# A change to a kernel

A Trainium2 kernel in raw Bass. Each change is traced through the code before it is run; then its result is given, and at the end why.

## The inputs

From the reference program:

~~~python
D_MODEL = 1024
BATCH = 1
SEQ = 1024
DEPTH = 2
N_EVEN = (DEPTH + 1) // 2
N_ODD = DEPTH // 2
MLA_HEADS = 8
MLA_NOPE = 64
MLA_ROPE = 32
MLA_V = 64
MLA_Q_RANK = 256
MLA_KV_RANK = 128
MLA_COLS = MLA_Q_RANK + MLA_KV_RANK + MLA_ROPE
MLA_SCALE = (MLA_NOPE + MLA_ROPE) ** -0.5
Q_BLOCK = 128
GDN_HEADS = 8
GDN_DK = 64
GDN_DV = 64
GDN_CONV = 4
GDN_CHUNK = 64
GDN_QKV = GDN_HEADS * (2 * GDN_DK + GDN_DV)
GDN_COLS = GDN_QKV + 2 * GDN_HEADS + GDN_HEADS * GDN_DV
HY_IN = MLA_COLS + GDN_COLS
HY_MIX = MLA_HEADS * MLA_V + GDN_HEADS * GDN_DV
RET_HEADS = 8
RET_DK = D_MODEL // RET_HEADS
RET_DV = 2 * D_MODEL // RET_HEADS
RET_CHUNK = 128
RET_IN = RET_HEADS * (2 * RET_DK + 2 * RET_DV)
RET_MIX = RET_HEADS * RET_DV
N_GROUPS = 4
EXPERTS_PER_GROUP = 8
N_EXPERTS = N_GROUPS * EXPERTS_PER_GROUP
TOP_K_IN_GROUP = 2
EXPERT_FF = 512
MOE_BLOCK = 128
ROPE_BASE = 10000.0
LN_EPS = 1e-5
RMS_EPS = 1e-6
DEEPNORM_ALPHA = (2.0 * DEPTH) ** 0.25
N_MOD = 6
~~~

The reference program's inputs, by name, type and shape:

~~~text
x: float32 [1, 1024, 1024]
c: float32 [1, 1024]
positions: int32 [1, 1024]
ada_w: float32 [2, 1024, 6144]
ada_b: float32 [2, 6144]
ln_mix_g: float32 [2, 1024]
ln_mix_b: float32 [2, 1024]
ln_ffn_g: float32 [2, 1024]
ln_ffn_b: float32 [2, 1024]
hy_w_in: float32 [1, 1024, 2480]
mla_q_norm: float32 [1, 256]
mla_w_uq: float32 [1, 256, 768]
mla_kv_norm: float32 [1, 128]
mla_w_ukv: float32 [1, 128, 1024]
gdn_conv_w: float32 [1, 4, 1536]
gdn_a_log: float32 [1, 8]
gdn_dt_bias: float32 [1, 8]
gdn_norm: float32 [1, 64]
hy_w_out: float32 [1, 1024, 1024]
ret_w_in: float32 [1, 1024, 6144]
ret_gn_g: float32 [1, 2048]
ret_gn_b: float32 [1, 2048]
ret_w_out: float32 [1, 2048, 1024]
moe_w_group: float32 [2, 1024, 4]
moe_b_group: float32 [2, 4]
moe_w_expert: float32 [2, 1024, 32]
moe_b_expert: float32 [2, 32]
moe_w_gate: float32 [2, 32, 1024, 512]
moe_w_up: float32 [2, 32, 1024, 512]
moe_w_down: float32 [2, 32, 512, 1024]
~~~

## The kernel

This version passes the check below. Parts that the changes do not touch are left out, as marked.

~~~python
import math
from contextlib import ExitStack
import numpy as np
import concourse.bass as bass
from concourse import mybir
from concourse.alu_op_type import AluOpType as ALU
P = 128
D = 1024
T = 1024
NT = T // P
KD = D // P
DEPTH = 2
NMOD = 6
ALPHA = (2.0 * DEPTH) ** 0.25
LN_EPS = 1e-5
RMS_EPS = 1e-6
NEG = -1.0e30
HEADS = 8
# ... lines 19 to 21 left out
MLA_SCALE = QD ** -0.5
GD = 64
# ... lines 24 to 27 left out
RDK, RDV = 128, 256
RET_MIX = HEADS * RDV
NG, EPG = 4, 8
NE = NG * EPG
# ... lines 32 to 34 left out
QUAD = 4
NFREQ = RDK // 2
NVEC = DEPTH * NMOD
FIRST = 2
# ... lines 39 to 52 left out
class Program:
    def __init__(self, nc, io):
        self.nc, self.io = nc, io
        self.keep = ExitStack()
    def sb(self, ctx, name, shape, dt=F32):
        return ctx.enter_context(self.nc.sbuf_tensor(name, shape, dt))
    def ps(self, ctx, name, shape, dt=F32):
        return ctx.enter_context(self.nc.psum_tensor(name, shape, dt))
    def sems(self, ctx, tag, *names):
        got = [self.nc.alloc_semaphore(f"{tag}_{n}") for n in names]
        def release():
            self.nc.clear_and_free_semaphores(got)
            self.nc.all_engine_barrier()
        ctx.callback(release)
        return got
def ada_panel(io, v, kk):
    layer, m = v // NMOD, v % NMOD
    return io["ada_w"][layer, kk * P:(kk + 1) * P, m * D:(m + 1) * D]
def constants(g, x):
    nc, io = g.nc, g.io
    k = g.keep
    g.ident = g.sb(k, "ident", [P, P])
    g.ones = g.sb(k, "ones", [P, P])
    g.upto = g.sb(k, "upto", [P, P])
    g.before = g.sb(k, "before", [P, P])
# ... lines 78 to 81 left out
    g.cols = g.sb(k, "cols", [P, P])
    g.convw = g.sb(k, "convw", [P, CONV, CT])
    g.mod = g.sb(k, "mod", [P, DEPTH, NMOD, KD])
# ... lines 85 to 87 left out
    with ExitStack() as ctx:
        rows = g.sb(ctx, "rows", [P, P])
# ... lines 90 to 104 left out
        w_in = g.sems(ctx, "c", *[f"w_in{i}" for i in range(FIRST * KD)])
        block = ctx.enter_context(nc.Block())
        @block.sync
        def _(sp):
            sp.dma_start(rows[NV:NV + KD, :], io["c"].rearrange("b (k p) -> (b k) p", p=P)).then_inc(vec_in, 16)
            sp.dma_start(rows[0:NV, :], io["ada_b"].rearrange("l (n p) -> (l n) p", p=P)).then_inc(vec_in, 16)
            sp.dma_start(rows[NV + KD:NV + KD + 2, :],
                         io["mla_q_norm"].rearrange("a (k p) -> (a k) p", p=P)).then_inc(vec_in, 16)
            sp.dma_start(rows[NV + KD + 2:NV + KD + 3, :], io["mla_kv_norm"]).then_inc(vec_in, 16)
            sp.dma_start(crow[:, :], io["gdn_conv_w"].rearrange("a j (m p) -> (a j m) p", p=P)).then_inc(vec_in, 16)
            for kk in range(KD):
                for v in range(FIRST):
                    sp.dma_start(wada[:, v, kk, :], ada_panel(io, v, kk)).then_inc(w_in[v * KD + kk], 16)
            for t in range(NT):
                sp.dma_start(g.xin[:, t, :], x[t * P:(t + 1) * P, :]).then_inc(g.x_in, 16)
# ... lines 120 to 205 left out
        def _(act):
            act.wait_ge(colsok, 1)
            act.activation(g.cact[:, :], g.cols[:, NV:NV + KD], ACT.Silu).then_inc(cactok, 1)
            for n, table in enumerate((g.sin, g.cos)):
                act.wait_ge(rope_arg, n + 1)
                act.activation(table[:, :, :], table[:, :, :], ACT.Sin).then_inc(ropes, 1)
    g.qnorm = g.cols[:, NV + KD:NV + KD + 2]
    g.kvnorm = g.cols[:, NV + KD + 2:NV + KD + 3]
def modulate(g, tag, x_dram, layer, which):
    nc = g.nc
    loaded = x_dram is None
    NB = NT if loaded else 4
    with ExitStack() as ctx:
# ... lines 219 to 222 left out
        block = ctx.enter_context(nc.Block())
        shift, scale = g.mod[:, layer, 3 * which, :], g.mod[:, layer, 3 * which + 1, :]
        @block.sync
        def _(sp):
            for t in range(0 if loaded else NT):
                if t >= 4:
                    sp.wait_ge(turned, 2 * (t - 4) + 2)
                sp.dma_start(xin[:, t % 4, :], x_dram[t * P:(t + 1) * P, :]).then_inc(x_in[t % 4], 16)
# ... lines 231 to 246 left out
        def take(eng, half, out):
            for t in range(NT):
                n = 2 * t + half
                eng.wait_ge(turned, n + 1)
                for j in range(4):
                    kk = 4 * half + j
                    dst, src = g.hT[:, kk, t * P:(t + 1) * P], pt[n % 4][:, j * P:(j + 1) * P]
                    if half == 0:
                        ins = eng.activation(dst, src, ACT.Identity, bias=shift[:, kk:kk + 1],
                                             scale=scale[:, kk:kk + 1])
# ... lines 257 to 261 left out
        def _(act):
            take(nc.scalar, 0, outs[0])
        @block.vector
        def _(dve):
            take(nc.vector, 1, outs[1])
def bc(ap, shape):
    return ap.to_broadcast(list(shape))
class GatedDelta:
    def __init__(self, g, ctx):
        sb = lambda name, shape: g.sb(ctx, "gd_" + name, shape)
# ... lines 272 to 279 left out
def gdn_convolve(g, o, d):
    nc, io = g.nc, g.io
    w_dram = io["hy_w_in"][0].rearrange("(k p) n -> p k n", p=P)
    H = HEADS
    NQK = 2 * H * GD // P
    with ExitStack() as ctx:
# ... lines 286 to 288 left out
        rn = [g.sb(ctx, f"gc_rn{u}", [P, T]) for u in range(2)]
# ... lines 290 to 296 left out
        rows = g.sb(ctx, "gc_rows", [NT * H, P])
# ... lines 298 to 306 left out
        w_in = g.sems(ctx, "gc", "w_in0", "w_in1")
        block = ctx.enter_context(nc.Block())
# ... lines 309 to 328 left out
        def _(pool):
            pool.memset(eps[:, :], RMS_EPS)
            pool.memset(pair[:, :], 0.0).then_inc(made, 1)
            pool.wait_ge(made, 1)
            for i in range(2):
                pool.memset(pair[64 * i:64 * i + 64, 64 * i:64 * i + 64], 1.0).then_inc(made, 1)
                pool.wait_ge(made, 2 + i)
            pool.wait_ge(made, 3)
            pool.memset(blank[:, :], 0.0).then_inc(blanked, 1)
            pool.wait_ge(vec_in, 48)
            for t in range(NT):
                gt = o.gate[:, t, :].rearrange("p (h d) -> p h d", d=GD)
                pool.tensor_tensor(gt, gt, bc(onorm[:, :].unsqueeze(1), [P, H, GD]), ALU.mult).then_inc(gained, 1)
# ... lines 342 to 462 left out
def hybrid_inputs(g, o):
    nc, io = g.nc, g.io
# ... lines 465 to 470 left out
    with ExitStack() as ctx:
# ... lines 472 to 493 left out
        b_in, = g.sems(ctx, "hi", "b_in")
        ada_in = g.sems(ctx, "hi", *[f"ada_in{i}" for i in range(KD)])
        block = ctx.enter_context(nc.Block())
        GROUPS = [(part, half) for half in range(2) for part in range(3)]
        @block.sync
        def _(sp):
            sp.dma_start(wa[:, :, 0:MLA_COLS], w_dram[:, :, 0:MLA_COLS]).then_inc(w_in, 16)
            sp.dma_start(wa[:, :, MLA_COLS:NA], w_dram[:, :, ab0:gate0]).then_inc(w_in, 16)
            sp.dma_start(wg[:, :, :], w_dram[:, :, gate0:HY_IN]).then_inc(gate_w_in, 16)
            for layer in range(DEPTH):
                sp.dma_start(ffn_b[2 * layer:2 * layer + 2, :],
                             io["ada_b"][layer:layer + 1, 3 * D:5 * D].rearrange("a (m n) -> (a m) n", m=2)).then_inc(b_in, 16)
            sp.dma_start(wq[:, :, :], io["mla_w_uq"][0].rearrange("(k p) n -> p k n", p=P)).then_inc(w2_in, 16)
            sp.dma_start(wv[:, :, :], io["mla_w_ukv"][0].rearrange("p (h n) -> p h n", h=HEADS)).then_inc(w2_in, 16)
            for v in range(FIRST, NVEC):
                for kk in range(KD):
                    if v > FIRST:
                        sp.wait_ge(added, (v - FIRST - 1) * KD + kk + 1)
                    sp.dma_start(o.mixT[:, kk, :], ada_panel(io, v, kk)).then_inc(ada_in[kk], 16)
# ... lines 513 to 586 left out
        def _(act):
# ... lines 588 to 601 left out
            for n, (part, half) in enumerate(GROUPS):
                act.wait_ge(latTd, n + 1)
                gain = g.qnorm[:, part:part + 1] if part < 2 else g.kvnorm
                act.activation(latT[:, part, half * 512:(half + 1) * 512], pa[n % 2][:, :], ACT.Copy,
                               scale=gain).then_inc(latTok, 1)
# ... lines 607 to 676 left out
def attention(g, o):
    nc, io = g.nc, g.io
    NB = T // P
# ... lines 680 to 683 left out
    with ExitStack() as ctx:
# ... lines 685 to 698 left out
        (w_in, krok, staged, kd, qd, kok, qok, scored, maxed, probs, turned, pTok, pv, topd, invd, normed, oTd, oTok) = g.sems(
            ctx, "at", "w_in", "krok", "staged", "kd", "qd", "kok", "qok", "scored", "maxed", "probs", "turned", "pTok",
            "pv", "topd", "invd", "normed", "oTd", "oTok")
        block = ctx.enter_context(nc.Block())
        PAIR = HEADS // 2
        @block.sync
        def _(sp):
            sp.dma_start(wk_all[:, :, :], io["mla_w_ukv"][0].rearrange("p (h n) -> p h n", h=HEADS)[:, :, 0:NOPE])\
                .then_inc(w_in, 16)
        @block.gpsimd
        def _(pool):
            pool.wait_ge(w_in, 16)
            with pool.Fori(0, PAIR) as m:
                for u in range(2):
                    pool.wait_ge(kd, m * 2)
                    pool.wait_ge(qd, m * 2)
                    qp = o.q[:, :, :, :].rearrange("p t (m u) d -> p t m u d", u=2)
                    wp = wk_all[:, :, :].rearrange("p (m u) d -> p m u d", u=2)
                    pool.tensor_copy(qs[u][:, :, :], qp[:, :, bass.ds(m, 1), u, :].rearrange("p t a d -> p t (a d)"))\
                        .then_inc(staged, 1)
                    pool.tensor_copy(wk[u][:, :], wp[:, bass.ds(m, 1), u, :].rearrange("p a d -> p (a d)"))\
                        .then_inc(staged, 1)
        @block.tensor
        def _(pe):
            def scores(m, n):
# ... lines 724 to 726 left out
                end = (i + 1) * P
# ... lines 728 to 775 left out
        def _(act):
            for u in range(2):
                act.copy(kT[u][NOPE:QD, :], o.krT[:, :]).then_inc(krok, 1)
            with act.Fori(0, PAIR) as m:
                for u in range(2):
                    act.wait_ge(kd, m * 2 + (u + 1))
                    act.copy(kT[u][0:NOPE, :], sc[0][0:NOPE, :]).then_inc(kok, 1)
                for n, (u, i) in enumerate(ITEMS):
                    act.wait_ge(maxed, m * NI + n + 1)
                    act.wait_ge(turned, m * NH + (upto_item[n - 2] if n >= 2 else 0))
                    act.activation(p[n % 2][:, 0:(i + 1) * P], sc[n % 2][:, 0:(i + 1) * P], ACT.Exp,
                                   bias=nmax[:, n:n + 1], scale=MLA_SCALE, accum_out=tot[:, n:n + 1]).then_inc(probs, 1)
                act.wait_ge(oTd, m + 1)
                act.copy(o.mixT[:, bass.ds(m, 1), :].rearrange("p a t -> p (a t)"), sc[0][:, :]).then_inc(oTok, 1)
# ... lines 790 to 820 left out
def delta_rule(g, o, d):
    nc = g.nc
    H, C, B = HEADS, P, 16
    W = H * GD
    with ExitStack() as ctx:
        sb = lambda name, shape, dt=F32: g.sb(ctx, "dr_" + name, shape, dt)
# ... lines 827 to 848 left out
        S = dict(zip(names, g.sems(ctx, "dr", *names)))
        grow_in, h_in, low_out, u_in, inv_out, inv_in = (
            g.sems(ctx, "dr", f"{n}0", f"{n}1") for n in ("grow_in", "h_in", "low_out", "u_in", "inv_out", "inv_in"))
        block = ctx.enter_context(nc.Block())
# ... lines 853 to 927 left out
        def _(pool):
# ... lines 929 to 980 left out
            def gated(c):
                pool.wait_ge(S["yd"], 2 * c + 2)
                gate = o.gate[:, c, :].rearrange("p (h d) -> p h d", d=GD)
# ... lines 984 to 997 left out
        def _(pe):
# ... lines 999 to 1059 left out
            def solved_values(r):
                wait("xd", 2 * r + 2)
                wait("s12d", r + 1)
                for h in range(H):
                    for i in range(2):
                        q = slice(64 * i, 64 * i + 64)
                        mm = pe.matmul(bank[7][q, h * GD:(h + 1) * GD], SF[r % 2][:, h, q], x[:, h, :], start=True, stop=True,
                                       skip_group_check=True)
# ... lines 1068 to 1299 left out
        self.gate = g.sb(ctx, "gdn_gate", [P, NT, HEADS * GD])
# ... lines 1301 to 1305 left out
class ResidualNorm:
    NZ, NX = 5, 4
    def __init__(self, g, ctx, tag, x_dram, out_dram, layer, gate, gain, bias):
        self.g, self.x_dram, self.out_dram = g, x_dram, out_dram
        self.gain_row, self.bias_row = gain, bias
        self.gate = g.mod[:, layer, gate, :]
        sb = lambda name, shape: g.sb(ctx, f"{tag}_{name}", shape)
        self.gate_b = sb("gate_b", [P, D])
        self.gain_b = sb("gain_b", [P, D])
        self.bias_b = sb("bias_b", [P, D])
        self.diag = sb("diag", [P, KD, P])
        self.x = [sb(f"x{i}", [P, D]) for i in range(self.NX)]
        self.z = [sb(f"z{i}", [P, D]) for i in range(self.NZ)]
        self.stats = sb("stats", [P, NT, 2, 6])
        self.mv = sb("mv", [P, NT, 2])
        self.rstd = sb("rstd", [P, NT])
        self.nmr = sb("nmr", [P, NT])
        names = "rows diagd gated gatec zmul zsum stat moments rooted rstdd nmrd normed gained done stored".split()
        self.S = dict(zip(names, g.sems(ctx, tag, *names)))
        self.x_in = g.sems(ctx, tag, *[f"x_in{i}" for i in range(self.NX)])
    def load_rows(self, sp):
        sp.dma_start(self.gain_b[:, :], self.gain_row.partition_broadcast(P)).then_inc(self.S["rows"], 16)
        sp.dma_start(self.bias_b[:, :], self.bias_row.partition_broadcast(P)).then_inc(self.S["rows"], 16)
    def load_x(self, sp, t):
        if t >= self.NX:
            sp.wait_ge(self.S["zsum"], t - self.NX + 1)
        sp.dma_start(self.x[t % self.NX][:, :], self.x_dram[t * P:(t + 1) * P, :])\
            .then_inc(self.x_in[t % self.NX], 16)
    def store(self, sp, t):
        sp.wait_ge(self.S["done"], t + 1)
        sp.dma_start(self.out_dram[t * P:(t + 1) * P, :], self.z[t % self.NZ][:, :]).then_inc(self.S["stored"], 16)
# ... lines 1337 to 1345 left out
    def gate_diag(self, dve):
        for kk in range(KD):
            dve.tensor_scalar(self.diag[:, kk, :], self.g.ident[:, :], self.gate[:, kk:kk + 1], None, ALU.mult)\
                .then_inc(self.S["diagd"], 1)
    def gate_rows(self, pe, banks):
        pe.wait_ge(self.S["diagd"], KD)
        for half in range(2):
            mm = pe.matmul(banks[:, half * 512:(half + 1) * 512], self.g.ones[:, :],
                           self.diag[:, 4 * half:4 * half + 4, :], start=True, stop=True)
        mm.then_inc(self.S["gated"], 1)
    def gate_copy(self, act, banks):
        act.wait_ge(self.S["gated"], 1)
        act.copy(self.gate_b[:, :], banks[:, :]).then_inc(self.S["gatec"], 1)
    def vector(self, dve, ready, y):
        for t in range(NT + 2):
            if t < NT:
                dve.wait_ge(ready, t + 1)
                self.sum_and_moments(dve, t, y[t % len(y)][:, :])
            if 0 <= t - 1 < NT:
                self.inverse_root(dve, t - 1)
            if 0 <= t - 2 < NT:
                self.apply_gain(dve, t - 2)
    def sum_and_moments(self, dve, t, y):
        S, z = self.S, self.z[t % self.NZ]
# ... lines 1370 to 1373 left out
        dve.tensor_tensor(z[:, :], y, self.gate_b[:, :], ALU.mult).then_inc(S["zmul"], 1)
# ... lines 1375 to 1379 left out
        for half in range(2):
# ... lines 1381 to 1384 left out
        dve.tensor_scalar(self.rstd[:, t:t + 1], self.mv[:, t, 1:2], LN_EPS, None, ALU.add).then_inc(S["moments"], 1)
    def inverse_root(self, dve, t):
        S, r = self.S, self.rstd[:, t:t + 1]
# ... lines 1388 to 1393 left out
        S, z = self.S, self.z[t % self.NZ]
# ... lines 1395 to 1397 left out
        dve.tensor_tensor(z[:, :], z[:, :], self.gain_b[:, :], ALU.mult).then_inc(S["gained"], 1)
    def scalar(self, act):
        S = self.S
        for t in range(NT + 1):
            if t < NT:
                act.wait_ge(S["moments"], 2 * t + 2)
                act.activation(self.rstd[:, t:t + 1], self.rstd[:, t:t + 1], ACT.Sqrt).then_inc(S["rooted"], 1)
            if t >= 1:
                p, z = t - 1, self.z[(t - 1) % self.NZ]
                act.wait_ge(S["nmrd"], p + 1)
                act.activation(z[:, :], z[:, :], ACT.Identity, bias=self.nmr[:, p:p + 1],
                               scale=self.rstd[:, p:p + 1]).then_inc(S["normed"], 1)
    def pool(self, pool, t):
        S, z = self.S, self.z[t % self.NZ]
        if t == 0:
            pool.wait_ge(S["rows"], 32)
        pool.wait_ge(S["gained"], t + 1)
        pool.tensor_tensor(z[:, :], z[:, :], self.bias_b[:, :], ALU.add).then_inc(S["done"], 1)
def mix_out(g, tag, mixT, nk, w, x_dram, out_dram, layer):
    nc, io = g.nc, g.io
    with ExitStack() as ctx:
        rn = ResidualNorm(g, ctx, tag, x_dram, out_dram, layer, 2, io["ln_mix_g"][layer], io["ln_mix_b"][layer])
        ws = g.sb(ctx, f"{tag}_w", [P, nk, D])
        py = [g.ps(ctx, f"{tag}_py{i}", [P, D]) for i in range(3)]
        proj, = g.sems(ctx, tag, "proj")
        w_in = g.sems(ctx, tag, *[f"w_in{i}" for i in range(nk // 4)])
        block = ctx.enter_context(nc.Block())
        wr = w.rearrange("(k p) n -> p k n", p=P)
        @block.sync
        def _(sp):
            for c in range(nk // 4):
                sp.dma_start(ws[:, 4 * c:4 * c + 4, :], wr[:, 4 * c:4 * c + 4, :]).then_inc(w_in[c], 16)
            rn.traffic(sp)
        @block.tensor
        def _(pe):
            rn.gate_rows(pe, py[2])
            for t in range(NT):
                if t == 2:
                    pe.wait_ge(rn.S["gatec"], 1)
                if t >= 3:
                    pe.wait_ge(rn.S["zmul"], t - 2)
                for kk in range(nk):
                    for half in range(2):
                        if t == 0 and half == 0 and kk % 4 == 0:
                            pe.wait_ge(w_in[kk // 4], 16)
                        mm = pe.matmul(py[t % 3][:, half * 512:(half + 1) * 512], mixT[:, kk, t * P:(t + 1) * P],
                                       ws[:, kk, half * 512:(half + 1) * 512], start=(kk == 0), stop=(kk == nk - 1))
                mm.then_inc(proj, 1)
        @block.vector
        def _(dve):
            rn.gate_diag(dve)
            rn.vector(dve, proj, py)
        @block.scalar
        def _(act):
            rn.gate_copy(act, py[2])
            rn.scalar(act)
        @block.gpsimd
        def _(pool):
            for t in range(NT):
                rn.pool(pool, t)
def retention(g, mixT):
    nc, io = g.nc, g.io
# ... lines 1460 to 1464 left out
    with ExitStack() as ctx:
        sb = lambda name, shape, dt=F32: g.sb(ctx, f"ret_{name}", shape, dt)
        w = [sb(f"w{u}", [P, KD, W]) for u in range(2)]
        gain = sb("gain", [P, HEADS, RDV])
        bias = sb("bias", [P, HEADS, RDV])
# ... lines 1470 to 1478 left out
        gate = [sb(f"gate{i}", [P, RDV]) for i in range(4)]
# ... lines 1480 to 1483 left out
        stats = [sb(f"stats{i}", [P, 6]) for i in range(2)]
        mv = [sb(f"mv{i}", [P, 2]) for i in range(2)]
        rstd = [sb(f"rstd{i}", [P, 1]) for i in range(2)]
# ... lines 1487 to 1496 left out
        S = dict(zip(names, g.sems(ctx, "ret", *names)))
        w_in = g.sems(ctx, "ret", "w_in0", "w_in1")
        block = ctx.enter_context(nc.Block())
# ... lines 1500 to 1502 left out
        for width in (RDK, RDK, RDV, RDV):
            cols = w_dram[:, :, at:at + HEADS * width].rearrange("p k (m u n) -> p k m u n", u=2, n=width)
# ... lines 1505 to 1507 left out
        pairs = HEADS // 2
        before = lambda m, s: m * STEPS + max(s, 0)
        after = lambda m, s: m * STEPS + s + 1
        @block.sync
        def _(sp):
            def panel(m, u):
                for off, width, cols in parts:
                    sp.dma_start(w[u][:, :, off:off + width], cols[:, :, bass.ds(m, 1), u, :]
                                 .rearrange("p k a n -> p k (a n)")).then_inc(w_in[u], 16)
            with sp.Fori(0, pairs) as m:
                for u in range(2):
                    sp.wait_ge(S["gates"], m * STEPS)
                    panel(m, u)
        @block.gpsimd
        def _(pool):
# ... lines 1523 to 1530 left out
            with pool.Fori(0, pairs) as m:
# ... lines 1532 to 1535 left out
                for s in range(STEPS):
# ... lines 1537 to 1539 left out
                    pool.tensor_tensor(zb, zb, head_gain[u][:, :], ALU.mult).then_inc(S["gained"], 1)
                    pool.wait_ge(S["gained"], m * 3 * STEPS + 3 * s + 1)
                    pool.tensor_tensor(zb, zb, head_bias[u][:, :], ALU.add).then_inc(S["gained"], 1)
                    pool.wait_ge(S["gained"], m * 3 * STEPS + 3 * s + 2)
                    pool.tensor_tensor(zb, zb, gate[s % 4][:, :], ALU.mult).then_inc(S["gained"], 1)
        @block.tensor
        def _(pe):
            with pe.Fori(0, pairs) as m:
                def project(s):
                    u, t = s // NT, s % NT
                    if t == 0:
                        pe.wait_ge(w_in[u], m * 64 + 64)
# ... lines 1552 to 1556 left out
                def project_gate(s):
                    u, t = s // NT, s % NT
                    pe.wait_ge(S["gated"], before(m, s - 1))
# ... lines 1560 to 1583 left out
                def turn_back(s):
                    pe.wait_ge(S["gained"], m * 3 * STEPS + 3 * s + 3)
# ... lines 1586 to 1603 left out
        def _(act):
            act.dma_start(gain[:, :, :].rearrange("p h n -> p (h n)"), io["ret_gn_g"][0].partition_broadcast(P))\
                .then_inc(S["rows"], 16)
            act.dma_start(bias[:, :, :].rearrange("p h n -> p (h n)"), io["ret_gn_b"][0].partition_broadcast(P))\
                .then_inc(S["rows"], 16)
# ... lines 1609 to 1613 left out
            with act.Fori(0, pairs) as m:
                def take(s):
# ... lines 1616 to 1620 left out
                    for i in range(2):
                        ins = act.activation(qk[s % 2][:, i, :], p_qkv[s % 2][:, i * RDK:(i + 1) * RDK], ACT.Copy,
                                             scale=dp[:, i, bass.ds(m, 1), u])
                    ins.then_inc(S["taken"], 1)
                def take_gate(s):
                    act.wait_ge(S["gates"], after(m, s))
                    act.wait_ge(S["gained"], m * 3 * STEPS + max(3 * (s - 3), 0))
                    act.activation(gate[s % 4][:, :], p_gate[s % 2][:, 0:RDV], ACT.Silu).then_inc(S["gated"], 1)
                def root(s):
                    act.wait_ge(S["moments"], m * 5 * STEPS + 5 * s + 5)
                    act.wait_ge(S["norms"], before(m, s - 1))
                    act.activation(rstd[s % 2][:, :], mv[s % 2][:, 1:2], ACT.Ln).then_inc(S["logs"], 1)
                    act.wait_ge(S["logs"], after(m, s))
                    act.activation(rstd[s % 2][:, :], rstd[s % 2][:, :], ACT.Exp, scale=-0.5).then_inc(S["roots"], 1)
# ... lines 1635 to 1656 left out
        def _(dve):
            dve.wait_ge(S["placed"], 1 + 3 * HEADS)
# ... lines 1659 to 1665 left out
            with dve.Fori(0, pairs) as m:
# ... lines 1667 to 1686 left out
                def finish(s):
                    u, t, st = s // NT, s % NT, state[s % 2]
                    dve.wait_ge(S["out"], after(m, s))
                    ch = Chain(dve, S["moments"], m * 5 * STEPS + 5 * s)
# ... lines 1691 to 1694 left out
                    ch.do(dve.bn_stats(stats[s % 2][:, :], p_out[:, 0:RDV]))
                    ch.mark(dve.tensor_scalar(st[:, :], st[:, :], cd[:, bass.ds(m, 1), u], None, ALU.mult))
                    ch.do(dve.bn_aggr(mv[s % 2][:, :], stats[s % 2][:, :]))
                    ch.mark(dve.tensor_scalar(mv[s % 2][:, 1:2], mv[s % 2][:, 1:2], LN_EPS, None, ALU.add))
                def centre(s):
                    dve.wait_ge(S["roots"], after(m, s))
                    dve.wait_ge(S["back"], before(m, s - 3))
                    dve.tensor_scalar(z[s % 4][:, :], p_out[:, 0:RDV], mv[s % 2][:, 0:1], rstd[s % 2][:, 0:1],
# ... lines 1703 to 1707 left out
                        rope(s)
                    if 0 <= s - 2 < STEPS:
                        centre(s - 2)
                    if 0 <= s - 1 < STEPS:
                        mask(s - 1)
# ... lines 1713 to 1718 stand in the diff
        self.expert = g.sb(ctx, f"{tag}_expert", [1, NBLK], I32)
        self.used = g.sb(ctx, f"{tag}_used", [1, 2], I32)
def route(g, tag, r, layer, ew):
    nc, io = g.nc, g.io
    NR = NG + NE
    BIG = 99.0
    with ExitStack() as ctx:
        sb = lambda name, shape, dt=F32: g.sb(ctx, f"{tag}_{name}", shape, dt)
        w = sb("w", [P, KD, NR])
        bias = sb("bias", [P, NR])
        L = sb("L", [P, NT, NR])
        iota_i = sb("iota_i", [P, P], I32)
        tok_i = sb("tok_i", [P, NT], I32)
        iota = sb("iota", [P, P])
        tok = sb("tok", [P, 2, NT])
# ... lines 1734 to 1739 stand in the diff
        es, t8 = sb("es", [P, NT, EPG]), sb("t8", [P, NT, EPG])
        O = [sb(f"O{i}", [P, NT, NE]) for i in range(2)]
        C = sb("C", [P, NT, NE])
        Cp = sb("Cp", [P, NT + 1, NE])
        cnt, nb, cum, zero, more = (sb(n, [P, NE]) for n in "cnt nb cum zero more".split())
        rsel, far, eid = (sb(n, [P, NT, 2]) for n in "rsel far eid".split())
# ... lines 1746 to 1753 left out
        be = sb("be", [1, NX, NE])
        bes = sb("bes", [1, NBLK])
        tokf = sb("tokf", [P, NBLK + QUAD])
        usf = sb("usf", [1, 2])
# ... lines 1758 to 1764 stand in the diff
        def _(sp):
            sp.dma_start(bias[:, 0:NG], io["moe_b_group"][layer].partition_broadcast(P)).then_inc(S["b_in"], 16)
            sp.dma_start(bias[:, NG:NR], io["moe_b_expert"][layer].partition_broadcast(P)).then_inc(S["b_in"], 16)
            with nc.allow_non_contiguous_dma(reason="the group logits' weights, 16 bytes a row"):
                sp.dma_start(w[:, :, 0:NG], io["moe_w_group"][layer].rearrange("(k p) n -> p k n", p=P))\
                    .then_inc(S["w_in"], 16)
                sp.dma_start(w[:, :, NG:NR], io["moe_w_expert"][layer].rearrange("(k p) n -> p k n", p=P))\
                    .then_inc(S["w_in"], 16)
            ew.first_loads(sp)
        @block.gpsimd
# ... lines 1775 to 1780 stand in the diff
            for t in range(NT):
                for kk in range(KD):
# ... lines 1783 to 1788 stand in the diff
            pe.matmul(pr[:, NT * NE:(NT + 1) * NE], g.ones[:, :], Cp[:, NT, :], start=True, stop=True)\
                .then_inc(S["ranked"], 1)
            for n in range(2 * NT):
                pe.wait_ge(S["hit"], 2 * n + 2)
                pe.matmul(pk[:, 0:NBLK], A[n % 2][:, :], B[n % 2][:, :], start=(n == 0), stop=(n == 2 * NT - 1))\
                    .then_inc(S["placed"], 1)
            pe.wait_ge(S["paired"], 1)
            for s_ in range(2):
                for c in range(2):
                    mm = pe.matmul(pl[c * 64:c * 64 + 64, s_ * NBLK:(s_ + 1) * NBLK], g.ident[:, s_ * 64:s_ * 64 + 64],
                                   pairf[:, :], start=True, stop=True, skip_group_check=True)
            mm.then_inc(S["dealt"], 1)
        @block.scalar
        def _(act):
            act.wait_ge(S["grp"], 1)
# ... lines 1804 to 1809 stand in the diff
            tt = lambda out, a, b, op: ch.do(dve.tensor_tensor(out, a, b, op))
            ts = lambda out, a, s1, s2, op0, op1=None: ch.do(
                dve.tensor_scalar(out, a, s1, s2, op0, op1) if op1 is not None else dve.tensor_scalar(out, a, s1, s2, op0))
            red = lambda out, a, op: ch.do(dve.tensor_reduce(out, a, AX.X, op))
            c3 = lambda ap, n: bc(ap.unsqueeze(2), [P, NT, n])
            def first_of(idx, v, top, n, t):
                tt(t, v, c3(top, n), ALU.is_lt)
                ch.do(dve.scalar_tensor_tensor(out=t, in0=t, scalar=BIG, in1=bc(iota[:, 0:n].unsqueeze(1), [P, NT, n]),
                                               op0=ALU.mult, op1=ALU.add))
                red(idx, t, ALU.min)
            dve.wait_ge(S["iotas"], 2)
# ... lines 1821 to 1826 left out
            dve.wait_ge(S["b_in"], 32)
            dve.wait_ge(S["logits"], 1)
            tt(L[:, :, :], pl[:, 0:NT * NR].rearrange("p (t n) -> p t n", n=NR), bc(bias[:, :].unsqueeze(1), [P, NT, NR]),
               ALU.add)
            G = L[:, :, 0:NG]
            E = L[:, :, NG:NR].rearrange("p t (g e) -> p t g e", e=EPG)
            red(gm[:, :], G, ALU.max)
            first_of(gi[:, :], G, gm[:, :], NG, g1h[:, :, :])
            dve.tensor_tensor(t4[:, :, :], G, c3(gm[:, :], NG), ALU.subtract).then_inc(S["grp"], 1)
# ... lines 1836 to 1846 left out
            dve.tensor_tensor(ex[:, :], m2[:, :], m1[:, :], ALU.subtract).then_inc(S["diff"], 1)
            dve.wait_ge(S["gexp"], 1)
            red(gs[:, :], t4[:, :, :], ALU.add)
            ch.do(dve.reciprocal(gs[:, :], gs[:, :]))
            dve.wait_ge(S["dexp"], 1)
# ... lines 1852 to 1863 left out
            dve.sem_inc(S["onehot"], 1)
            dve.wait_ge(S["ranked"], 1)
# ... lines 1866 to 1890 left out
            for n in range(2 * NT):
                t, k = n // 2, n % 2
                if n >= 2:
                    dve.wait_ge(S["placed"], n - 1)
                dve.tensor_scalar(A[n % 2][:, :], iota[:, :], lo[:, t, k:k + 1], tok[:, k, t:t + 1], ALU.is_equal,
                                  ALU.mult).then_inc(S["hit"], 1)
                dve.tensor_scalar(B[n % 2][:, :], iota[:, 0:NBLK], hi[:, t, k:k + 1], None, ALU.is_equal)\
                    .then_inc(S["hit"], 1)
# ... lines 1899 to 1907 left out
            dve.wait_ge(S["placed"], 2 * NT)
            ts(r.full[:, :], pk[64:65, 0:NBLK], 0.5, None, ALU.is_gt)
            ts(pairf[:, :], pk[:, 0:NBLK], 0.5, float(4 * PAIRS), ALU.is_lt, ALU.mult)
            dve.scalar_tensor_tensor(out=pairf[:, :], in0=pk[:, 0:NBLK], scalar=-1.0, in1=pairf[:, :],
                                     op0=ALU.add, op1=ALU.add).then_inc(S["paired"], 1)
            dve.wait_ge(S["paired"], 1)
# ... lines 1914 to 1917 left out
            dve.wait_ge(S["dealt"], 1)
            ts(r.dest[:, :, :].rearrange("p s n -> p (s n)"), pl[:, 0:2 * NBLK], 2.0, low_half[:, 0:1], ALU.mult, ALU.add)
class ExpertWeights:
    AHEAD = 3
    def __init__(self, g, ctx, tag, layer):
        io = g.io
        self.g, self.ctx, self.tag = g, ctx, tag
        self.gu = [g.sb(ctx, f"{tag}_gu{u}", [P, 2, KD, FF]) for u in range(self.AHEAD)]
        self.d = [g.sb(ctx, f"{tag}_d{u}", [P, FF // P, D]) for u in range(2)]
        self.gu_in = g.sems(ctx, tag, *[f"gu_in{u}" for u in range(QUAD)])
        self.d_in = g.sems(ctx, tag, "d_in0", "d_in1")
# ... lines 1929 to 1946 left out
def experts(g, tag, r, ew, x_dram, y_dram, layer):
    nc, io = g.nc, g.io
# ... lines 1949 to 1952 left out
    shift, scale = g.ffn_mod[:, layer, 0, :], g.ffn_mod[:, layer, 1, :]
    ew.last_slot()
    with ExitStack() as ctx:
        sb = lambda name, shape, dt=F32: g.sb(ctx, f"{tag}_{name}", shape, dt)
# ... lines 1957 to 1967 left out
        pd = [g.ps(ctx, f"{tag}_pd{s}", [P, 512]) for s in range(2)]
        names = "xt_a xt_b xa xd gu_a gu_b silu_a silu_b hid_a hid_b ht hTd down_a down_b ya yb asked left blanked".split()
        S = dict(zip(names, g.sems(ctx, tag, *names)))
        pairs = {n: g.sems(ctx, tag, n + "0", n + "1") for n in "idxd didxd x_in stored".split()}
        block = ctx.enter_context(nc.Block())
# ... lines 1973 to 1976 left out
        def reach(eng, sem, value):
            if not isinstance(value, int) or value > 0:
                eng.wait_ge(sem, value)
        expert = r.expert[:, :].rearrange("a (m u) -> a m u", u=QUAD)
        full = r.full[:, :].rearrange("a (m u) -> a m u", u=QUAD)
        def turns(m, u, ahead):
            v = u + ahead
            return (m * 2 + v // 2), v % 2
        @block.sync
        def _(sp):
# ... lines 1987 to 2004 left out
            end = quad_last(sp)
# ... lines 2006 to 2009 left out
        def _(pool):
            tk = r.token[:, :].rearrange("p (m u) -> p m u", u=QUAD)
            def gather(m, u, col):
# ... lines 2013 to 2015 left out
                pool.tensor_copy(idx[b][:, :], col).then_inc(pairs["idxd"][b], 1)
                pool.wait_ge(pairs["idxd"][b], k + 1)
                pool.sem_inc(S["asked"], 1)
                pool.indirect_dma_start(out=xg[b][:, :], out_offset=None, in_=x_dram,
                                        in_offset=bass.IndirectOffsetOnAxis(ap=idx[b][:, :], axis=0),
                                        bounds_check=T - 1, oob_is_err=False)\
                    .then_inc(pairs["x_in"][b], 16)
            yd = y_dram.rearrange("r (c n) -> (r c) n", c=2)
            dest = r.dest[:, :, :].rearrange("p s (m u) -> p m u s", u=QUAD)
            def scatter(m, u, dst):
                k, b = turns(m, u, 0)
                pool.wait_ge(S["ya"], m * QUAD + (u + 1))
                pool.wait_ge(S["yb"], m * QUAD + (u + 1))
                reach(pool, pairs["stored"][b], k * 32)
                pool.tensor_copy(didx[b][:, :], dst).then_inc(pairs["didxd"][b], 1)
                pool.wait_ge(pairs["didxd"][b], k + 1)
                pool.sem_inc(S["asked"], 1)
                for s in range(2):
                    pool.indirect_dma_start(out=yd, out_offset=bass.IndirectOffsetOnAxis(ap=didx[b][:, s:s + 1], axis=0),
                                            in_=y[b][:, s, :], in_offset=None, bounds_check=2 * PAIRS - 1, oob_is_err=False)\
                        .then_inc(pairs["stored"][b], 16)
# ... lines 2037 to 2045 left out
            end = quad_last(pool)
# ... lines 2047 to 2050 left out
        def _(pe):
            def turn(m, u):
                k, b = turns(m, u, 0)
                pe.wait_ge(pairs["x_in"][b], k * 16 + 16)
# ... lines 2055 to 2077 left out
            def down(u, s):
                for k in range(KF):
                    for half in range(2):
                        mm = pe.matmul(pd[s][half * HALF:(half + 1) * HALF, :], hidT[:, s, k % 2, k // 2, :],
                                       ew.d[u % 2][:, k, half * DH:(half + 1) * DH], start=(k == 0), stop=(k == KF - 1),
                                       skip_group_check=True)
                return mm
            def downs(m, u, second):
# ... lines 2086 to 2090 left out
                down(u, 0).then_inc(S["down_a"], 1)
                with pe.If(second > 0):
                    down(u, 1).then_inc(S["down_b"], 1)
                with pe.Else():
                    pe.sem_inc(S["down_b"], 1)
# ... lines 2096 to 2130 left out
            end = quad_last(pe)
            hid_turn(end, QUAD - 1)
            downs(end, QUAD - 1, is_full(end, QUAD - 1))
        @block.scalar
        def _(act):
            def take(m, u):
                reach(act, S["xt_a"], m * QUAD + (u + 1))
                reach(act, S["gu_a"], m * QUAD + (u - 1))
                reach(act, S["gu_b"], m * QUAD + (u - 1))
                for j in range(4):
                    ins = act.activation(xT[u % 2][:, j, :], px[0][:, j * P:(j + 1) * P], ACT.Identity,
                                         bias=shift[:, j:j + 1], scale=scale[:, j:j + 1])
                ins.then_inc(S["xa"], 1)
            def silus(m, u):
                act.wait_ge(S["gu_a"], m * QUAD + (u + 1))
                reach(act, S["hid_a"], m * QUAD + u)
                act.activation(hs[0][:, :], pgu[0][:, 0:FH], ACT.Silu).then_inc(S["silu_a"], 1)
# ... lines 2148 to 2171 stand in the diff
        @block.vector
        def _(dve):
            def take(m, u):
                reach(dve, S["xt_b"], m * QUAD + (u + 1))
                reach(dve, S["gu_a"], m * QUAD + (u - 1))
                reach(dve, S["gu_b"], m * QUAD + (u - 1))
                for j in range(4):
                    ins = dve.tensor_scalar(xT[u % 2][:, 4 + j, :], px[1][:, j * P:(j + 1) * P], scale[:, 4 + j:5 + j],
                                            shift[:, 4 + j:5 + j], ALU.mult, ALU.add)
                ins.then_inc(S["xd"], 1)
            def hidden(m, u):
                for s, (silu, done) in enumerate((("silu_a", "hid_a"), ("silu_b", "hid_b"))):
                    dve.wait_ge(S[silu], m * QUAD + (u + 1))
                    reach(dve, S["ht"], m * QUAD + u)
                    dve.tensor_tensor(hid[s][:, :], hs[s][:, :], pgu[s][:, FH:FF], ALU.mult).then_inc(S[done], 1)
            def hid_copy(m, u):
                dve.wait_ge(S["ht"], m * QUAD + (u + 1))
                reach(dve, S["down_a"], m * QUAD + u)
                reach(dve, S["down_b"], m * QUAD + u)
                dve.tensor_copy(hidT[:, :, :, :, :].rearrange("p s j h t -> p (s j h t)"), ph[:, :])\
# ... lines 2192 to 2200 stand in the diff
                    hid_copy(0, u - 1)
                take(*((0, u + 1) if u < QUAD - 1 else (1, 0)))
                hidden(0, u)
                if u:
                    half_copy(0, u - 1)
# ... lines 2206 to 2209 left out
                    take(*((m, u + 1) if u < QUAD - 1 else (m + 1, 0)))
                    hidden(m, u)
                    half_copy(*back)
            end = quad_last(dve)
            hid_copy(end, QUAD - 1)
# ... lines 2215 to 2277 stand in the diff
        with ExitStack() as ectx:
            ew = ExpertWeights(g, ectx, f"{tag}w", layer)
            with ExitStack() as hctx:
                modulated(g, hctx, f"{tag}h")
                modulate(g, f"{tag}m", x_dram, layer, 1)
                route(g, f"{tag}r", r, layer, ew)
            experts(g, f"{tag}e", r, ew, x_dram, g.y_dram, layer)
        combine(g, f"{tag}c", r, g.y_dram, x_dram, out_dram, layer)
def modulated(g, ctx, tag):
    g.hT = ctx.enter_context(g.nc.sbuf_tensor(f"hT_{tag}", [P, KD, T], F32, side="right"))
def layer_1(g, x2, out):
    nc, io = g.nc, g.io
    x3 = nc.dram_tensor("x3", [T, D], F32).ap()
# ... lines 2291 to 2298 left out
def build(nc, io, out):
# ... lines 2300 to 2302 left out
    with g.keep:
# ... lines 2304 to 2306 left out
        g.x_in, = g.sems(xctx, "m0", "x_all")
# ... lines 2308 to 2330 left out
def kernel(**inputs):
# ... lines 2332 to 2336 left out
    arrays, io = {}, {}
    for name in _INS:
        a = _np.ascontiguousarray(inputs[name])
        arrays[f"in_{name}_dram"] = a
        io[name] = nc.dram_tensor(f"in_{name}_dram", a.shape, _mybir.dt.from_np(a.dtype), kind="ExternalInput").ap()
# ... lines 2342 to 2345 left out
~~~

## The check

Each version is built for the chip and then run in the instruction-level simulator with its race detector on. The run must end, and the outputs must be finite and agree with the reference within bounds. A version can fail by a data race, a semaphore race, a deadlock, NaN or inf, wrong values, a read of memory that it has not written, or a refusal by the build. The simulator fills memory that was never written with NaN and refuses most reads of bytes that still belong to an earlier tile.

## Change 1, to the kernel above

~~~diff
--- before.py
+++ after.py
@@ -1713,6 +1713,7 @@
 class Routing:
     def __init__(self, g, ctx, tag):
         self.weight = g.sb(ctx, f"{tag}_weight", [P, NT, 2])
+        self.gate = g.sb(ctx, f"{tag}_gate", [P, D // 2])
         self.dest = g.sb(ctx, f"{tag}_dest", [P, 2, NBLK], I32)
         self.token = g.sb(ctx, f"{tag}_token", [P, NBLK + QUAD], I32)
         self.full = g.sb(ctx, f"{tag}_full", [1, NBLK], I32)
@@ -1734,6 +1735,7 @@
         low_half = sb("low_half", [P, 1])
         slot = sb("slot", [P, NT, 2], I32)
         pairf = sb("pairf", [P, NBLK])
+        diag = sb("diag", [P, KD, P])
         gm, gs, gi, m1, m2, i1, i2, ex, tw = (sb(n, [P, NT]) for n in "gm gs gi m1 m2 i1 i2 ex tw".split())
         t4, g1h = sb("t4", [P, NT, NG]), sb("g1h", [P, NT, NG])
         t32 = sb("t32", [P, NT, NG, EPG])
@@ -1758,7 +1760,8 @@
         pl = g.ps(ctx, f"{tag}_pl", [P, 512])
         pr = g.ps(ctx, f"{tag}_pr", [P, 512])
         pk = g.ps(ctx, f"{tag}_pk", [P, 512])
-        names = "w_in b_in iotas logits steps grp gexp diff dexp onehot ranked hit placed paired dealt".split()
+        pgate = g.ps(ctx, f"{tag}_pgate", [P, 512])
+        names = "w_in b_in iotas logits steps grp gexp diff dexp onehot ranked hit placed paired dealt diagd gated gatec".split()
         S = dict(zip(names, g.sems(ctx, tag, *names)))
         block = ctx.enter_context(nc.Block())
         @block.sync
@@ -1775,6 +1778,8 @@
         def _(pool):
             pool.iota(iota_i[:, :], [[1, P]], base=0, channel_multiplier=0).then_inc(S["iotas"], 1)
             pool.iota(tok_i[:, :], [[P, NT]], base=1, channel_multiplier=1).then_inc(S["iotas"], 1)
+            pool.tensor_tensor(diag[:, :, :], bc(g.ident[:, :].unsqueeze(1), [P, KD, P]),
+                               bc(g.mod[:, layer, 5, :].unsqueeze(2), [P, KD, P]), ALU.mult).then_inc(S["diagd"], 1)
         @block.tensor
         def _(pe):
             pe.wait_ge(S["w_in"], 32)
@@ -1783,6 +1788,11 @@
                     mm = pe.matmul(pl[:, t * NR:(t + 1) * NR], g.hT[:, kk, t * P:(t + 1) * P], w[:, kk, :],
                                    start=(kk == 0), stop=(kk == KD - 1))
             mm.then_inc(S["logits"], 1)
+            pe.wait_ge(S["diagd"], 1)
+            for c in range(2):
+                mm = pe.matmul(pgate[c * 64:c * 64 + 64, :], g.ones[:, 0:64], diag[:, 4 * c:4 * c + 4, :], start=True,
+                               stop=True, skip_group_check=True)
+            mm.then_inc(S["gated"], 1)
             pe.wait_ge(S["onehot"], 1)
             pe.matmul(pr[:, 0:NT * NE], g.before[:, :], C[:, :, :], start=True, stop=False)
             pe.matmul(pr[:, 0:NT * NE], g.ones[:, :], Cp[:, 0:NT, :], start=False, stop=True)
@@ -1804,6 +1814,8 @@
             act.activation(t4[:, :, :], t4[:, :, :], ACT.Exp).then_inc(S["gexp"], 1)
             act.wait_ge(S["diff"], 1)
             act.activation(ex[:, :], ex[:, :], ACT.Exp).then_inc(S["dexp"], 1)
+            act.wait_ge(S["gated"], 1)
+            act.copy(r.gate[:, :], pgate[:, :]).then_inc(S["gatec"], 1)
         @block.vector
         def _(dve):
             ch = Chain(dve, S["steps"])
@@ -2148,24 +2160,15 @@
                 act.wait_ge(S["gu_b"], m * QUAD + (u + 1))
                 reach(act, S["hid_b"], m * QUAD + u)
                 act.activation(hs[1][:, :], pgu[1][:, 0:FH], ACT.Silu).then_inc(S["silu_b"], 1)
-            def store(m, u):
-                k, b = turns(m, u, 0)
-                act.wait_ge(S["down_a"], m * QUAD + (u + 1))
-                reach(act, pairs["stored"][b], k * 32)
-                act.copy(y[b][:, 0, :], pd[0][:, :]).then_inc(S["ya"], 1)
             take(0, 0)
             for u in range(QUAD):
                 silus(0, u)
                 take(*((0, u + 1) if u < QUAD - 1 else (1, 0)))
-                if u:
-                    store(0, u - 1)
             with act.Fori(1, quads_used(act)) as m:
                 for u in range(QUAD):
                     silus(m, u)
                     take(*((m, u + 1) if u < QUAD - 1 else (m + 1, 0)))
-                    store(*((m, u - 1) if u else (m - 1, QUAD - 1)))
             end = quad_last(act)
-            store(end, QUAD - 1)
             for b in range(2):
                 act.wait_ge(pairs["stored"][b], end * 64 + 64)
             act.sem_inc(S["left"], 1)
@@ -2192,9 +2195,10 @@
                     .then_inc(S["hTd"], 1)
             def half_copy(m, u):
                 k, b = turns(m, u, 0)
-                dve.wait_ge(S["down_b"], m * QUAD + (u + 1))
                 reach(dve, pairs["stored"][b], k * 32)
-                dve.tensor_copy(y[b][:, 1, :], pd[1][:, :]).then_inc(S["yb"], 1)
+                for s, (down, done) in enumerate((("down_a", "ya"), ("down_b", "yb"))):
+                    dve.wait_ge(S[down], m * QUAD + (u + 1))
+                    dve.tensor_tensor(y[b][:, s, :], pd[s][:, :], r.gate[:, :], ALU.mult).then_inc(S[done], 1)
             take(0, 0)
             for u in range(QUAD):
                 if u:
@@ -2215,63 +2219,100 @@
             half_copy(end, QUAD - 1)
 def combine(g, tag, r, y_dram, x_dram, out_dram, layer):
     nc, io = g.nc, g.io
-    NR = 4
+    NR, NB = 4, 3
     with ExitStack() as ctx:
-        rn = ResidualNorm(g, ctx, tag, x_dram, out_dram, layer, 5, io["ln_ffn_g"][layer], io["ln_ffn_b"][layer])
-        rows = [[g.sb(ctx, f"{tag}_r{k}_{b}", [P, D]) for b in range(NR)] for k in range(2)]
-        weights = g.sb(ctx, f"{tag}_weights", [P, NT, 2, P])
-        py = [g.ps(ctx, f"{tag}_py{i}", [P, D]) for i in range(3)]
-        weighed, summed = g.sems(ctx, tag, "weighed", "summed")
+        sb = lambda name, shape: g.sb(ctx, f"{tag}_{name}", shape)
+        gain_b, bias_b = sb("gain_b", [P, D]), sb("bias_b", [P, D])
+        x = [sb(f"x{b}", [P, D]) for b in range(NR)]
+        rows = [[sb(f"r{k}_{b}", [P, D]) for b in range(NR)] for k in range(2)]
+        z = [sb(f"z{b}", [P, D]) for b in range(NR)]
+        weights = sb("weights", [P, NT, 2, P])
+        alpha = sb("alpha", [P, P])
+        stats = sb("stats", [P, NT, 2, 6])
+        mv, rstd, nmr = sb("mv", [P, NT, 2]), sb("rstd", [P, NT]), sb("nmr", [P, NT])
+        py = [g.ps(ctx, f"{tag}_py{i}", [P, D]) for i in range(NB)]
+        names = "vec_in weighed summed stat moments rooted rstdd nmrd normed gained done stored".split()
+        S = dict(zip(names, g.sems(ctx, tag, *names)))
         r_in = g.sems(ctx, tag, *[f"r_in{b}" for b in range(NR)])
         block = ctx.enter_context(nc.Block())
         @block.sync
         def _(sp):
-            def load_rows(t):
+            for t in range(NT):
                 if t >= NR:
-                    sp.wait_ge(summed, t - NR + 1)
+                    sp.wait_ge(S["summed"], t - NR + 1)
                 for k in range(2):
                     sp.dma_start(rows[k][t % NR][:, :], y_dram[k * T + t * P:k * T + (t + 1) * P, :])\
                         .then_inc(r_in[t % NR], 16)
-            for t in range(NT + 3):
-                if t < NT:
-                    load_rows(t)
-                    rn.load_x(sp, t)
+                sp.dma_start(x[t % NR][:, :], x_dram[t * P:(t + 1) * P, :]).then_inc(r_in[t % NR], 16)
                 if t == 1:
-                    rn.load_rows(sp)
-                if t >= 3:
-                    rn.store(sp, t - 3)
-            sp.wait_ge(rn.S["stored"], 16 * NT)
-        @block.gpsimd
-        def _(pool):
-            for t in range(NT):
-                rn.pool(pool, t)
+                    sp.dma_start(gain_b[:, :], io["ln_ffn_g"][layer].partition_broadcast(P)).then_inc(S["vec_in"], 16)
+                    sp.dma_start(bias_b[:, :], io["ln_ffn_b"][layer].partition_broadcast(P)).then_inc(S["vec_in"], 16)
         @block.tensor
         def _(pe):
-            rn.gate_rows(pe, py[2])
-            pe.wait_ge(weighed, 2 * NT)
+            pe.wait_ge(S["weighed"], 2 * NT + 1)
             for t in range(NT):
-                pe.wait_ge(r_in[t % NR], 32 * (t // NR + 1))
-                if t == 2:
-                    pe.wait_ge(rn.S["gatec"], 1)
-                if t >= 3:
-                    pe.wait_ge(rn.S["zmul"], t - 2)
+                pe.wait_ge(r_in[t % NR], 48 * (t // NR + 1))
+                if t >= NB:
+                    pe.wait_ge(S["normed"], t - NB + 1)
                 for half in range(2):
+                    cols = slice(half * 512, (half + 1) * 512)
                     for k in range(2):
-                        mm = pe.matmul(py[t % 3][:, half * 512:(half + 1) * 512], weights[:, t, k, :],
-                                       rows[k][t % NR][:, half * 512:(half + 1) * 512], start=(k == 0), stop=(k == 1))
-                mm.then_inc(summed, 1)
+                        pe.matmul(py[t % NB][:, cols], weights[:, t, k, :], rows[k][t % NR][:, cols], start=(k == 0), stop=False)
+                    mm = pe.matmul(py[t % NB][:, cols], alpha[:, :], x[t % NR][:, cols], start=False, stop=True)
+                mm.then_inc(S["summed"], 1)
         @block.vector
         def _(dve):
-            rn.gate_diag(dve)
+            dve.tensor_scalar(alpha[:, :], g.ident[:, :], ALPHA, None, ALU.mult).then_inc(S["weighed"], 1)
             for t in range(NT):
                 for k in range(2):
                     dve.tensor_scalar(weights[:, t, k, :], g.ident[:, :], r.weight[:, t, k:k + 1], None, ALU.mult)\
-                        .then_inc(weighed, 1)
-            rn.vector(dve, summed, py)
+                        .then_inc(S["weighed"], 1)
+            for n in range(NT + 2):
+                if n < NT:
+                    t = n
+                    dve.wait_ge(S["summed"], t + 1)
+                    for half in range(2):
+                        dve.bn_stats(stats[:, t, half, :], py[t % NB][:, half * 512:(half + 1) * 512]).then_inc(S["stat"], 1)
+                    dve.wait_ge(S["stat"], 2 * t + 2)
+                    dve.bn_aggr(mv[:, t, :], stats[:, t, :, :].rearrange("p a b -> p (a b)")).then_inc(S["moments"], 1)
+                    dve.wait_ge(S["moments"], 2 * t + 1)
+                    dve.tensor_scalar(rstd[:, t:t + 1], mv[:, t, 1:2], LN_EPS, None, ALU.add).then_inc(S["moments"], 1)
+                if 0 <= n - 1 < NT:
+                    t = n - 1
+                    root = rstd[:, t:t + 1]
+                    dve.wait_ge(S["rooted"], t + 1)
+                    dve.reciprocal(root, root).then_inc(S["rstdd"], 1)
+                    dve.wait_ge(S["rstdd"], t + 1)
+                    dve.scalar_tensor_tensor(out=nmr[:, t:t + 1], in0=mv[:, t, 0:1], scalar=-1.0, in1=root,
+                                             op0=ALU.mult, op1=ALU.mult).then_inc(S["nmrd"], 1)
+                if 0 <= n - 2 < NT:
+                    t = n - 2
+                    if t == 0:
+                        dve.wait_ge(S["vec_in"], 32)
+                    dve.wait_ge(S["normed"], t + 1)
+                    dve.tensor_tensor(z[t % NR][:, :], z[t % NR][:, :], gain_b[:, :], ALU.mult).then_inc(S["gained"], 1)
         @block.scalar
         def _(act):
-            rn.gate_copy(act, py[2])
-            rn.scalar(act)
+            for n in range(NT + 1):
+                if n < NT:
+                    act.wait_ge(S["moments"], 2 * n + 2)
+                    act.activation(rstd[:, n:n + 1], rstd[:, n:n + 1], ACT.Sqrt).then_inc(S["rooted"], 1)
+                if n >= 1:
+                    t = n - 1
+                    act.wait_ge(S["nmrd"], t + 1)
+                    if t >= NR:
+                        act.wait_ge(S["stored"], 16 * (t - NR + 1))
+                    act.activation(z[t % NR][:, :], py[t % NB][:, :], ACT.Identity, bias=nmr[:, t:t + 1],
+                                   scale=rstd[:, t:t + 1]).then_inc(S["normed"], 1)
+        @block.gpsimd
+        def _(pool):
+            pool.wait_ge(S["vec_in"], 32)
+            for t in range(NT):
+                pool.wait_ge(S["gained"], t + 1)
+                pool.tensor_tensor(z[t % NR][:, :], z[t % NR][:, :], bias_b[:, :], ALU.add).then_inc(S["done"], 1)
+                pool.wait_ge(S["done"], t + 1)
+                pool.dma_start(out_dram[t * P:(t + 1) * P, :], z[t % NR][:, :]).then_inc(S["stored"], 16)
+            pool.wait_ge(S["stored"], 16 * NT)
 def moe(g, tag, x_dram, out_dram, layer):
     with ExitStack() as ctx:
         r = Routing(g, ctx, tag)
~~~

### Trace

1. Hunks in order.
   - Routing gains `gate` [P, 512].
   - route gains `diag` [P, KD, P], the PSUM tile `pgate` (2 KiB, one bank) and semaphores diagd, gated, gatec. It also gains one Pool multiply, two matmuls and one ACT copy.
   - experts loses ACT's `store`. DVE's `half_copy` now multiplies `pd[0]` and `pd[1]` by `r.gate` into `y[b]`.
   - combine drops ResidualNorm. PE adds `ALPHA*x` through a scaled identity, DVE takes statistics from PSUM, ACT normalises PSUM into `z`, and Pool adds the bias and stores.

2. Pool in route: `pool.tensor_tensor(diag, bc(g.ident), bc(g.mod[:, layer, 5, :]))`. All operands are SBUF, so the rule that GpSimd cannot touch PSUM is kept. The product is diag[p,kk,j] = ident[p,j]*mod[p,kk]. The removed ResidualNorm read the same `g.mod` index 5, and it is filled in an earlier block. Nothing on Pool blocks `diagd`.

3. PE in route: after `diagd` 1, each c writes `pgate[c*64:c*64+64, :]`, with stationary ones[:, 0:64] and a moving operand of 4*128 = 512 columns. Row m gets mod[j, 4c+kk] at column kk*128+j, which is gate element c*512 + column.
   Both matmuls use `start=True` in one bank. The Trainium skill's PSUM page says the clear covers only the quadrants written; c=0 writes quadrants 0-1 and c=1 writes 2-3, and neither accumulates. The increment sits on the second matmul, and matmuls complete in order. ACT's read after `gated` 1 is therefore ordered, and its bank is separate from pl, pr and pk.

4. Could the new waits deadlock route? PE waits for diagd before onehot, and diagd depends on nothing from PE. ACT's wait on gated stands last, after dexp. No other wait hangs on it. Nobody waits on `gatec`, but `r.gate` is read only in the experts block, after route's block ends and the release runs `all_engine_barrier`.

5. Does the gate layout match in experts? `down` writes `pd[s][half*HALF:(half+1)*HALF, :]` from d columns `half*DH`. That is D half 0 on the low 64 partitions and D half 1 on the high 64. `r.gate` has the same layout, so the elementwise product is right for both s. DVE takes one PSUM operand and one SBUF operand, which respects the limit of one PSUM tensor input.

6. Waits in `half_copy`, by hand.
   - u=0, m=0: k=0, so `reach` skips. DVE waits down_a ≥ 1 and writes y[0][:,0,:] with ya=1; then down_b ≥ 1 and yb=1.
   - u=2: k=1, b=0, so stored[0] ≥ 32. Both scatters of turn 0 have then landed, and these are all the increments issued on that semaphore.
   - Last turn of quad `end`: k = end*2+1, so stored[1] ≥ end*64+32, again everything issued before it.
   Pool's scatter waits for both ya and yb at m*QUAD+u+1, and each is still incremented once per turn.

7. Could moving ya to DVE make a cycle? PE increments down_a before down_b of the same turn, and DVE already waited for down_b at this place. ya(u-1) now arrives beside yb(u-1), so any PE wait on ya is met where its yb wait is. The lines holding those PE waits are left out.

8. Did ACT's removed wait on down_a protect anything else? `take` guards xT by gu_a and gu_b. `silus` guards hs by hid_a and hid_b. ACT no longer touches `pd` or `y`. It still waits for `stored` at end*64+64 on both slots before leaving, so y_dram is complete for combine. When the second half is not full, DVE still reads `pd[1]` as the old copy did; its blanking is not printed, and a finite gate factor does not change which bytes are read.

9. combine's loads. Each t puts three DMAs on r_in[t%4], and PE waits `48*(t//NR+1)`: 48 for t=0, 96 for t=7. Reloading at t=4 waits for summed ≥ 1, after PE consumed the first 48. So each wait is for the full count. `vec_in` is waited for at 32, its total.

10. PE, DVE and ACT. weighed reaches 1+16 = 17 = 2*NT+1. Per half, k=0 starts, k=1 adds, and the alpha matmul adds and stops. py takes 3*4 KiB, six banks. At t=3 PE waits for normed ≥ 1, so ACT has read py[0], and ACT came after DVE's statistics through nmrd. At t=7 it waits for normed ≥ 5, covering t=4 on py[1]. DVE reads tile n while ACT reads an earlier one, on other banks.
    moments goes 2t+1 then 2t+2, DVE waits for the first and ACT for the second. rooted, rstdd and nmrd each advance one per tile, so the in-place rstd chain is closed on all sides.

11. Progress in the loops: DVE at n=3 needs summed 4, so normed 1. ACT n=1 needs moments 4 and nmrd 1, both from DVE n=1. At n=7 DVE needs normed 5, from ACT n=5, which needs moments 12, nmrd 5 and stored ≥ 16. The first store needs only gained 1, from DVE n=2. No cycle.

12. z reuse: ACT at t=4 waits `stored` ≥ 16, at t=7 ≥ 64. Can other increments meet this? Pool issues store 0 and then store 1 without waiting, all on one semaphore, so several stores may be in flight. The DMA page warns that partial completions of a later transfer can fill a count on a shared semaphore. On that reading z[0] could be overwritten early.
    The removed code likewise issued stores through one `stored` semaphore with no wait between them. It reused z[0] at t=5 with five slots, though the DVE lines guarding that reuse are left out. Whether the checker treats one queue's completions as ordered is not printed, so the doubt remains open as a possible semaphore race.

13. Pool's `done` wait precedes each DMA, and the final wait for 16*NT = 128 closes output completion.

14. Values: PE sums w0*gate*y0 + w1*gate*y1 + ALPHA*x, then normalisation, gain and bias. This is the old order of operations with the gate moved ahead of a linear sum. Space: route grows by 6 KiB, and combine's new tiles are about 81 KiB with expert weights released.

15. Weighing: layout, counts and PSUM banks close. The riskiest new access is ACT's write of `z[t % NR]`, ordered by `act.wait_ge(S["stored"], 16 * (t - NR + 1))`, which holds if stores of one queue complete in order; otherwise the failure would be a semaphore race. The forecast is a pass, with that reservation.

Verdict before the run: it passes the check (chance of passing: 66 in 100).

### Result

The version failed with a semaphore race.

~~~text
SemaphoreRace: Activation (I-10532) waits for semaphore $111 f0c_stored >= 16, which can be met by Pool (I-10552) (incremented it to 16) and also by Pool (I-10560) (incremented it to 48): on hardware the wait may pass after either.
~~~

## Trying a fix

Step 12 found it: ACT's wait for `f0c_stored` >= 16 guards z[0]. Pool's I-10552 reaches 16 with the first store, while I-10560, reaching 48 with the third, is ordered neither after it nor after the wait. Each `z` slot needs its own semaphore.

~~~diff
--- before.py
+++ after.py
@@ -2232,7 +2232,8 @@
         mv, rstd, nmr = sb("mv", [P, NT, 2]), sb("rstd", [P, NT]), sb("nmr", [P, NT])
         py = [g.ps(ctx, f"{tag}_py{i}", [P, D]) for i in range(NB)]
-        names = "vec_in weighed summed stat moments rooted rstdd nmrd normed gained done stored".split()
+        names = "vec_in weighed summed stat moments rooted rstdd nmrd normed gained done".split()
         S = dict(zip(names, g.sems(ctx, tag, *names)))
         r_in = g.sems(ctx, tag, *[f"r_in{b}" for b in range(NR)])
+        stored = g.sems(ctx, tag, *[f"stored{b}" for b in range(NR)])
         block = ctx.enter_context(nc.Block())
         @block.sync
@@ -2302,5 +2303,5 @@
                     act.wait_ge(S["nmrd"], t + 1)
                     if t >= NR:
-                        act.wait_ge(S["stored"], 16 * (t - NR + 1))
+                        act.wait_ge(stored[t % NR], 16 * (t // NR))
                     act.activation(z[t % NR][:, :], py[t % NB][:, :], ACT.Identity, bias=nmr[:, t:t + 1],
                                    scale=rstd[:, t:t + 1]).then_inc(S["normed"], 1)
@@ -2312,6 +2313,7 @@
                 pool.tensor_tensor(z[t % NR][:, :], z[t % NR][:, :], bias_b[:, :], ALU.add).then_inc(S["done"], 1)
                 pool.wait_ge(S["done"], t + 1)
-                pool.dma_start(out_dram[t * P:(t + 1) * P, :], z[t % NR][:, :]).then_inc(S["stored"], 16)
-            pool.wait_ge(S["stored"], 16 * NT)
+                pool.dma_start(out_dram[t * P:(t + 1) * P, :], z[t % NR][:, :]).then_inc(stored[t % NR], 16)
+            for b in range(NR):
+                pool.wait_ge(stored[b], 16 * (NT // NR))
 def moe(g, tag, x_dram, out_dram, layer):
     with ExitStack() as ctx:
~~~

Tiles 4 to 7 each wait for 16 on their own slot. The second store on that slot follows ACT's wait through `normed`, `gained` and `done`, so it cannot fill the count. Pool's last waits ask for 32 on each of four semaphores, the full total. The change adds three semaphores, still fewer in combine than the removed version used. What remains is a fault elsewhere that the first message hid, such as wrong values. Chance of passing: 88 in 100.

The patched version passed the check.

The run confirms that a semaphore for each `z` slot removes the race and that the check finds no other fault behind it; the patched version was not run on a chip. It cures the fault and keeps up to four stores in flight. "Each `z` slot needs its own semaphore" is too strong: a wait by Pool for each store before it issues the next would also close the race, at the price of that overlap.

## Why change 1 failed

The deciding rule is on the DMA page: a DMA's 16 engines finish independently, so transfers in flight on one semaphore can fill a count before the earlier one has landed.

A chip could be harmed too: the DMA page reports such an early pass on trn2, and ACT could overwrite `z[0]` while store 0 still reads it.

The trace in hindsight. Step 12 reached the right lines and cited the right warning, then left the doubt open on how "one queue's completions" are ordered. Step 15 turned this into a pass "if stores of one queue complete in order". They need not: nothing orders DMAs across the 16 engines, and the rule above therefore asks for one semaphore per in-flight slot.

Step 12 also leaned on the removed code's single `stored`. That code stored from SP and had five slots, and since its reuse guard is left out, it supports nothing here.

The missing work was a count of stores in flight at the wait: the printed loops allow four at t=4, and the threshold 16 is below their total of 64. At t=7 the threshold 64 is computed rightly, but stores 0 to 6 can be issued by then, for a total of 112, so that wait has the same fault. The patched version gives t=7 a wait for 16 on its own slot's semaphore, where store 3 alone can meet it. The final wait for 128 was sound, because it is the full total. The counts 48 and 96 on `r_in` and 17 on `weighed` hold.

To carry over. When a change reuses a slot behind a wait on a DMA semaphore, count how many transfers on that semaphore can be issued before the wait clears. If that total exceeds the threshold, the wait may be met by increments that it does not count; ordering those after the ones that it counts, for instance by a completion wait before the later transfer is issued, closes this. Issue order on one queue does not give that order.
